# A change to a kernel

A Trainium2 kernel in raw Bass. Each change is traced through the code before it is run; then its result is given, and at the end why.

## The inputs

From the reference program:

~~~python
D_MODEL = 1024
BATCH = 1
SEQ = 512
DEPTH = 1
N_MEM = 256
EPS = 1e-6
GLA_HEADS = 4
GLA_DK = D_MODEL // (2 * GLA_HEADS)
GLA_DV = D_MODEL // GLA_HEADS
GLA_RANK = 16
GLA_GATE_NORM = 16.0
GLA_CHUNK = 64
DSA_HEADS = 8
DSA_KV_HEADS = 2
DSA_HD = D_MODEL // DSA_HEADS
IDX_HEADS = 8
IDX_DIM = 64
TOPK_MAX = 256
Q_BLOCK = 128
REL_BUCKETS = 32
REL_MAX_DIST = 128
X_HEADS = 4
X_HD = D_MODEL // X_HEADS
N_BRANCH = 3
SPLIT_SIZES = (
    GLA_HEADS * GLA_DK,
    GLA_HEADS * GLA_DK,
    GLA_HEADS * GLA_DV,
    GLA_RANK,
    GLA_HEADS * GLA_DV,
    DSA_HEADS * DSA_HD,
    DSA_KV_HEADS * DSA_HD,
    DSA_KV_HEADS * DSA_HD,
    IDX_HEADS * IDX_DIM,
    IDX_DIM,
    IDX_HEADS,
    DSA_HEADS * DSA_HD,
    X_HEADS * X_HD,
    X_HEADS * X_HD,
    N_BRANCH * D_MODEL,
)
W_IN_COLS = 11352
DEPTH_2 = 2
N_A_LAYERS = DEPTH_2 // 2
N_B_LAYERS = DEPTH_2 - N_A_LAYERS
HEAD_DIM = 64
ROPE_THETA = 10000.0
MLSTM_HEADS = 4
MLSTM_DQK = MLSTM_DV // 2
MLSTM_CHUNK = 64
def setup_inputs(seed=0):
    out = dict(first_inputs(seed))
    for name, value in second_inputs(seed + 1).items():
        if name != "x":
            out[name + "_2"] = value
    return out
def setup_inputs(seed=0):
    import zlib
    import numpy as np
    out = dict(_drawn_inputs(seed))
    spreads = {}
    factors = {'g_mem': 5.444,
     'g_mem_2': 3.64,
     'sinks_b_2': 27.334,
     'b_gla_a': 3.147,
     'g_gla': 2.872,
     'g_mlstm_out_2': 3.06,
     'g_kv_2': 8.0}
    for name, (base, spread) in spreads.items():
        noise = np.random.default_rng([zlib.crc32(name.encode()), seed]).standard_normal(out[name].shape)
        drawn = base * np.exp(spread * noise) if base else spread * noise
        out[name] = __import__('jax').numpy.asarray(drawn.astype(out[name].dtype))
    for name, factor in factors.items():
        out[name] = (out[name] * factor).astype(out[name].dtype)
    return out
~~~

## The kernel

This version passes the check below. Parts that the changes do not touch are left out, as marked.

~~~python
import math
from contextlib import ExitStack
import numpy as np
import concourse.bass as bass
from concourse import mybir
F32 = mybir.dt.float32
F32R = mybir.dt.float32r
I32 = mybir.dt.int32
U32 = mybir.dt.uint32
ALU = mybir.AluOpType
ACT = mybir.ActivationFunctionType
AX = mybir.AxisListType
P = 128
D = 1024
T = 512
NT = T // P
KT = D // P
C = 256
M = 256
# ... lines 20 to 25 left out
X_H, X_HD = 4, 256
ML_H, ML_DK, ML_DV = 4, 96, 192
# ... lines 28 to 41 left out
V_PRE, V_MEM, V_GLA, V_MIX0, V_FFN0, V_KV, V_MIX1, V_FFN1, V_MEM0, V_MEM1 = (
# ... lines 43 to 45 left out
V_COLS = V_ALL + DSA_H
# ... lines 47 to 111 left out
class Waits:
    def __init__(self, eng, chain):
        self.eng, self.chain, self.at, self.links = eng, chain, {}, 0
    def next(self, sem, by=1):
        self.at[sem.name] = self.at.get(sem.name, 0) + by
        self.eng.wait_ge(sem, self.at[sem.name])
# ... lines 118 to 121 left out
def build(nc, stream, x_in, mem_in, mem2_in, consts, cols, gposts, wup, gmlb, pos_in, line, out):
    ctx = ExitStack()
    with ctx:
# ... lines 125 to 128 left out
            def place(tensor, at, shape, dt=F32):
                with ExitStack() as inner:
                    if at:
                        inner.enter_context(nc.sbuf_tensor(f"before_{tensor}", [P, int(at * 256)], F32))
                    return inner.enter_context(nc.sbuf_tensor(tensor, shape, dt))
# ... lines 134 to 139 left out
        K = sb("K", [P, K_ALL])
        V = sb("V", [P, V_COLS])
        gpost = sb("gpost", [P, D])
        small = sb("small", [P, 512])
        place, close = region("H", 32)
        hhi = place("hhi", 0, [P, KT, T], F32R)
        hlo = place("hlo", 16, [P, KT, T], F32R)
# ... lines 147 to 150 left out
        xp2 = place("xp2", 0, [P, MEM_H, NT, M])
        xpt2 = [place("xpt2a", 16, [P, 2, 2, T]), place("xpt2b", 0, [P, 2, 2, T])]
        mo = place("mo", 28, [P, 2, T])
        close()
        place, close = region("XR", 16)
        X = place("X", 0, [P, NT, D])
# ... lines 157 to 162 stand in the diff
        ylo = place("ylo", 16, [P, KT, T], F32R)
        merged = place("merged", 32, [P, KT, T])
        dhi = place("dhi", 64, [P, KT, T], F32R)
        dlo = place("dlo", 80, [P, KT, T], F32R)
        xn = place("xn", 64, [P, NT, D])
        xn_merged = place("xn_merged", 32, [P, NT, D])
# ... lines 169 to 188 left out
        zbuf = place("zbuf", 32, [P, KT, T])
        gsq = place("gsq", 28, [P, KT, P])
# ... lines 191 to 199 left out
        xq = place("xq", 48, [P, 8, T])
        mk = place("mk", 64, [P, 8, M])
        mv = place("mv", 72, [P, 2, D])
        xo = place("xo", 80, [P, 8, T])
        memx = place("memx", 64, [P, 2, D])
        memxa = place("memxa", 0, [P, 2, D])
# ... lines 206 to 213 stand in the diff
        lk = place("lk", 40, [P, ML_H, T])
        lv = place("lv", 48, [P, NT, ML_H, ML_DV + 1])
        lo = place("lo", 61, [P, NT, 768])
        mq = place("mq", 73, [P, 2, T])
        gT = place("gT", 81, [P, T])
        Lb = place("Lb", 83, [P, ML_H, T])
        at = place("at", 8, [P, NT, T])
        hm = place("hm", 16, [P, NT, ML_H, ML_DV])
        yahi = place("yahi", 32, [P, KT, T], F32R)
        yalo = place("yalo", 0, [P, KT, T], F32R)
        ljunk = place("ljunk", 94, [P, ML_DV])
        gmb = place("gmb", 91, [P, 768])
        bhi = place("bhi", 0, [P, KT, T], F32R)
        blo = place("blo", 16, [P, KT, T], F32R)
# ... lines 228 to 246 left out
        PS = ctx.enter_context(nc.psum_tensor("PS", [P, 8, 512], F32))
        low = slice(IDX_D, BIAS_ROW + 1)
        ident = K[:, K_ID:K_ID + P]
# ... lines 250 to 285 left out
        def logit_banks(u):
            return 2 * (u % 2) + (4 if u < 2 else 0)
# ... lines 288 to 290 left out
        S = {}
# ... lines 292 to 298 left out
        pair_free = [sem(f"pair_free{p}") for p in range(2)]
# ... lines 300 to 313 left out
        def _(pe):
# ... lines 315 to 321 left out
            def slot_begin():
                pe.wait_ge(lo_ready[n % 2], n // 2 + 1)
                if m >= 2:
                    pe.wait_ge(pair_free[m % 2], m // 2)
            def gemm_features(hi, lo, groups=(0, P), tokens=T, arrival=None, between=None):
                nonlocal n, m
                slot_begin()
                p = n % 2
                for g, c in enumerate(groups):
                    for i, k in enumerate(row_order(m) if arrival is normed else range(KT)):
                        if between and i % 4 == 0:
                            between(g, i // 4)
                        if arrival and g == 0:
                            arrival(i)
                        last = three(PS[:, 2 * (m % 2) + g, 0:tokens], i, KT,
                                     (whi[:, p, k, c:c + P], wlo[:, p, k, c:c + P]), (hi[:, k, :], lo[:, k, :]))
                last.then_inc(slot_used[p], 1)
                n, m = n + 1, m + 1
            def gemm_tokens(hi, lo, width=C, tiles=NT, arrival=None, between=None):
# ... lines 341 to 372 left out
            def stored():
                for b in range(2):
                    pe.wait_ge(pair_free[b], (m + 1 - b) // 2)
            def all_but_last_stored():
                pe.wait_ge(pair_free[m % 2], m // 2)
            def turn_normed(src, ready):
                stored()
                tiles = src.shape[1]
                for t in range(tiles):
                    w.next(ready)
                    for k in row_order(m):
                        last = nc.tensor.transpose(PS[:, k, t * P:t * P + P], src[:, t, k * P:k * P + P], ident)
                        if t == tiles - 1:
                            last.then_inc(S["norm_turned"], 1)
                w.next(S["hlo_ready"], 2)
            def normed(i):
                if i >= 2:
                    w.next(S["hlo_ready"])
            def attention(units, logits, turn, values, slot=None):
                for u in range(-2, units + 1):
                    if u + 2 < units:
                        if u >= 0:
                            w.next(S["p_exp"])
                        logits(u + 2, logit_banks(u + 2)).then_inc(S["lg_psum"], 1)
# ... lines 397 to 399 left out
                    if 0 <= u < units:
# ... lines 401 to 403 left out
                        turn(u).then_inc(S["p_turned"], 1)
                    if u >= 1:
# ... lines 406 to 409 left out
                        values(u - 1).then_inc(S["pv_psum"], 1)
                w.next(S["p_exp"], 2)
                w.next(S["o_copied"])
            def memory_pairs(q_, slot=None):
                def logits(u):
                    b = 0 if u else 4
                    for t in range(NT):
                        for i in range(2):
                            r = slice(MEM_HD * i, MEM_HD * i + MEM_HD)
                            last = nc.tensor.matmul(PS[:, b + 2 * i + t // 2, (t % 2) * C:(t % 2) * C + M],
                                                    q_[r, u, t * P:t * P + P], mk2[r, u, :], start=True, stop=True)
                            if t == NT - 1:
                                last.then_inc(S["lg_psum"], 1)
                def turn(h):
                    b = (0 if h // 2 else 4) + 2 * (h % 2)
                    w.next(S["p_norm"])
                    for j in range(2):
                        for t in range(NT):
                            last = nc.tensor.transpose(PS[:, b + j, t * P:t * P + P], xp2[:, h, t, j * P:j * P + P], ident)
                    last.then_inc(S["p_turned"], 1)
                def values(u):
                    w.next(S["pt_ready"], 2)
                    for j in range(2):
                        for i in range(2):
                            h = 2 * u + i
                            last = nc.tensor.matmul(PS[MEM_HD * i:MEM_HD * i + MEM_HD, 0 if u else 4, :],
                                                    mv2[:, j, h * MEM_HD:h * MEM_HD + MEM_HD], xpt2[u][:, i, j, :],
                                                    start=(j == 0), stop=(j == 1))
                    last.then_inc(S["pv_psum"], 1)
                logits(0)
                if slot:
                    slot()
                stored()
                logits(1)
                for h in range(3):
                    turn(h)
                values(0)
                turn(3)
# ... lines 448 to 474 stand in the diff
                        w.next(S["relu_ready"])
# ... lines 476 to 483 stand in the diff
                    gemm_features(yhi, ylo, arrival=None if c else arrival)
            pe.wait_ge(S["ident_loaded"], 16)
            turn_normed(xn, S["xn_ready"])
            gemm_features(hhi, hlo, groups=(0,), arrival=normed)
            gemm_features(hhi, hlo)
            pe.wait_ge(S["tables_loaded"], 16)
            pe.wait_ge(pair_free[0], 1)
            for t in range(NT):
                nc.tensor.transpose(PS[:, 4, t * 32:t * 32 + 32], spT[IDX_D:IDX_D + 32, t * P:t * P + P],
                                    ident[IDX_D:IDX_D + 32, IDX_D:IDX_D + 32])
            nc.tensor.matmul(PS[0:DSA_H, 5, 0:384], relb_v, hot, start=True, stop=True).then_inc(S["iw_turned"], 1)
            gemm_features(hhi, hlo)
# ... lines 496 to 543 left out
            def gla_tile(t):
# ... lines 545 to 550 left out
                if t + 1 < NT:
                    pe.wait_ge(pair_free[m % 2], m // 2)
# ... lines 553 to 597 left out
            def logits(u):
                pair_, qt = u // NT, u % NT
                if u:
                    w.next(S["lg_ready"])
                if qt == 0:
                    pe.wait_ge(pair_free[query_slot[pair_] % 2], query_slot[pair_] // 2 + 1)
                for i in range(2):
                    last = nc.tensor.matmul(PS[:, 4 + i, 0:(qt + 1) * P], dq[:, 2 * pair_ + i, qt * P:qt * P + P],
                                            dk[:, pair_ // 2, 0:(qt + 1) * P], start=True, stop=True)
                last.then_inc(S["lg_psum"], 1)
            def turn(u):
                w.next(S["p_norm"])
                if u:
                    w.next(S["o_copied"])
                for i in range(2):
                    for b in range(u % NT + 1):
                        last = nc.tensor.transpose(PS[:, 6 + i, b * P:b * P + P], lg[:, u % 2, i, b * P:b * P + P], ident)
                last.then_inc(S["p_turned"], 1)
            def values(u):
                kv, qt = u // NT // 2, u % NT
                w.next(S["pt_ready"])
                if u == 0:
                    pe.wait_ge(pair_free[value_slot % 2], value_slot // 2 + 1)
                for i in range(2):
                    for b in range(qt + 1):
                        last = nc.tensor.matmul(PS[:, 6, i * P:i * P + P], dv[:, b, kv * P:kv * P + P], pt[:, i, b, :],
                                                start=(b == 0), stop=(b == qt))
                last.then_inc(S["pv_psum"], 1)
            def units(first):
                def at(g, late):
                    u = first + g
                    if late:
                        values(u)
                    else:
                        turn(u)
                        if u + 1 < 4 * NT:
                            logits(u + 1)
                return at
            query_slot, value_slot = [m + 1, m + 3, m + 5, m + 7], m + 2
            gemm_features(hhi, hlo)
            gemm_features(hhi, hlo)
            gemm_tokens(hhi, hlo, between=lambda t: logits(0) if t == 2 else None)
            for c in range(7):
                gemm_features(hhi, hlo, between=units(2 * c))
# ... lines 642 to 663 stand in the diff
                    w.next(S["y_lo"])
            project(dhi, dlo, pair_split)
            def feed_forward():
                nonlocal n, m
                turn_normed(xn, S["xn_ready"])
                h0 = w.at[S["hlo_ready"].name]
                w.at[S["hlo_ready"].name] += 6
# ... lines 671 to 675 left out
                with pe.Fori(0, FFT // 2) as i:
                    for p, g, kk, mm in ((a, ga, ka, ma), (b, gb, kb, mb)):
                        pe.wait_ge(lo_ready[p], i + (kk + 1))
                        pe.wait_ge(pair_free[g], i + mm)
                        for j in range(2):
                            for at_, k in enumerate(order):
                                if p == a and j == 0 and at_ >= 2:
                                    pe.wait_ge(S["hlo_ready"], h0 + at_ - 1)
# ... lines 684 to 794 left out
            def logits(h, bank):
                place_, kv = SWA_ORDER.index(h), h // 3
                r = slice(SW_HD * (kv % 2), SW_HD * (kv % 2) + SW_HD)
                for t in range(NT):
                    k0 = max(t - 1, 0) * P
                    o0 = 0 if t else P
                    last = nc.tensor.matmul(PS[:, bank + t // 2, (t % 2) * C + o0:(t % 2) * C + C],
                                            qrT[r, place_ // 2, t * P:t * P + P], krT[r, kv // 2, k0:t * P + P], start=True, stop=True)
                return last
            def turn(h):
                for j in range(7):
                    t, b = (j + 1) // 2, (j + 1) % 2
                    last = nc.tensor.transpose(PS[:, 4 + j // 4, (j % 4) * P:(j % 4) * P + P], slg[:, h % 3, t, b * P:b * P + P], ident)
                return last
            def values(h):
                kv = h // 3
                ro = slice(SW_HD * (h % 2), SW_HD * (h % 2) + SW_HD)
                for t in range(NT):
                    for b in range(0 if t else 1, 2):
                        last = nc.tensor.matmul(PS[ro, 6, t * P:t * P + P], sv[:, t + b - 1, kv * SW_HD:(kv + 1) * SW_HD],
                                                spt[:, h % 2, 2 * t + b - 1, :], start=(b == (0 if t else 1)), stop=(b == 1))
                return last
# ... lines 817 to 822 left out
        def _(act):
            w = Waits(act, S["act_chain"])
            n = m = 0
            def copy(out_, in_, scale=1.0, func=ACT.Copy):
                return nc.scalar.activation(out_, in_, func, scale=scale)
# ... lines 828 to 839 left out
            def taken(instruction):
                nonlocal n, m
                instruction.then_inc(pair_free[m % 2], 1)
# ... lines 843 to 846 left out
            def store_features(dst, c, scale=1.0, tokens=T):
                computed()
                taken(copy(dst[:, 2 * c:2 * c + 2, :], pair()[:, :, 0:tokens], scale))
# ... lines 850 to 852 left out
            def passed(splits=True):
                nonlocal n, m
                if splits:
                    split(n + 2)
                n, m = n + 1, m + 1
            def row_root(src, junk, t, out_, signal):
                w.link(nc.scalar.activation(junk[:, t], src[:, t], ACT.Square, accum_out=ss[:, out_ + t:out_ + t + 1]))
                nc.scalar.activation(root[:, out_ + t:out_ + t + 1], ss[:, out_ + t:out_ + t + 1], ACT.Sqrt, bias=epsv,
                                     scale=1.0 / D).then_inc(S[signal], 1)
# ... lines 862 to 868 left out
            def memory_roots(src, junk, loads):
                row_roots(src, junk, 2, 8, lambda t: act.wait_ge(S["mem_loaded"], 16 * loads), "mem_root")
            def upper(gain, hi, ks=None):
                for k in ks or row_order(m):
                    w.next(S["norm_turned"])
                    copy(hi[:, k, :], PS[:, k, 0:hi.shape[2]], V[:, gain + k:gain + k + 1]).then_inc(S["hhi_ready"], 1)
# ... lines 875 to 901 left out
            def project(junk):
                root_table()
                for c in range(3):
                    computed()
                    o_squares(c, pair_tokens(), junk)
                    passed()
                last_slot(4, junk, o_mix, True)
            def output_part(src, c, dst):
                copy(dst, src[:, 2 * c:2 * c + 2, :]).then_inc(S["y_hi"], 1)
# ... lines 911 to 913 left out
            def z_products(o):
                for c in range(4):
                    computed()
                    taken(copy(ztmp[:, :, :], pair(), func=ACT.Silu))
                    output_upper(o, c)
# ... lines 919 to 928 stand in the diff
                    taken(copy(gsig[:, :, :], pair(), func=ACT.Sigmoid))
                    passed()
                    if last:
                        w.next(S["merged_ready"])
                        copy(dhi[:, 2 * c:2 * c + 2, :], merged[:, 2 * c:2 * c + 2, :]).then_inc(S["y_hi"], 1)
            def attention(units, exps, turned, output, beside=None, slot=None):
                for u in range(-2, units + 1):
                    if 0 <= u < units:
                        w.next(S["p_turned"])
                        turned(u).then_inc(S["pt_ready"], 1)
                        if beside and u < 3:
                            beside(u)
                    if u + 2 < units:
                        w.next(S["lg_ready"])
                        exps(u + 2).then_inc(S["p_exp"], 1)
                    if slot and u == -1:
                        slot()
                    if u >= 1:
                        w.next(S["pv_psum"])
                        output(u - 1).then_inc(S["o_copied"], 1)
                w.next(S["o_copied"], units)
            def row_exps(p, b, h):
                for t in range(NT):
# ... lines 952 to 961 stand in the diff
                def exps(h):
                    w.next(S["lg_ready"])
                    row_exps(xp2[:, h], bank(h), h).then_inc(S["p_exp"], 1)
                def turned(h):
                    w.next(S["p_turned"])
                    copy(xpt2[h // 2][:, h % 2], PS[:, bank(h):bank(h) + 2, :]).then_inc(S["pt_ready"], 1)
                    if beside and h < 3:
                        beside(h)
                def output(u):
                    w.next(S["pv_psum"])
                    copy(dst[:, u, :], PS[:, 0 if u else 4, :]).then_inc(S["o_copied"], 1)
                exps(0)
                exps(1)
                if slot:
                    slot()
# ... lines 977 to 1062 left out
            def exps(u):
# ... lines 1064 to 1068 left out
                last.then_inc(S["p_exp"], 1)
            def turned(u):
                w.next(S["p_turned"])
                blocks = u % NT + 1
                copy(pt[:, :, 0:blocks, :], PS[:, 6:8, 0:blocks * P].rearrange("p i (b q) -> p i b q", q=P)).then_inc(S["pt_ready"], 1)
            def output(u):
                w.next(S["pv_psum"])
                heads, qt = 2 * (u // NT), u % NT
                copy(do[:, heads:heads + 2, qt * P:(qt + 1) * P], PS[:, 6, 0:2 * P].rearrange("p (i q) -> p i q", i=2))\
                    .then_inc(S["o_copied"], 1)
            def z_store():
                computed()
                taken(copy(ztmp[:, :, :], pair(), func=ACT.Silu))
            store_features(dk, 0)
            store_features(dq, 0, DSA_HD ** -0.5)
            exps(0)
            for u in range(4 * NT):
# ... lines 1086 to 1088 left out
                elif u in (2, 6, 10):
                    store_features(dq, (u + 2) // 4, DSA_HD ** -0.5)
                elif u % 2 == 0:
                    z_store()
                if u in (5, 9, 13):
                    output_upper(do, (u - 5) // 4)
                if u + 1 < 4 * NT:
                    exps(u + 1)
# ... lines 1097 to 1112 stand in the diff
                nonlocal n, m
                upper(gain, hhi)
                split(n + 1)
                sg, su = n % 2, (n + 1) % 2
                kg, ku = n // 2, (n + 1) // 2
                pg = m % 2
                r0 = w.at.get(S["ffn_a"].name, 0)
                with act.Fori(0, FFT // 2) as i:
                    act.wait_ge(slot_used[sg], i + (kg + 1))
                    copy(fs[:, :, :], PS[:, 2 * pg:2 * pg + 2, :], func=ACT.Silu).then_inc(pair_free[pg], 1)
# ... lines 1123 to 1145 left out
            for c in range(4):
# ... lines 1147 to 1149 left out
                dst = (lq if c < 2 else lk)[0:ML_DK, 2 * (c % 2):2 * (c % 2) + 2, :]
# ... lines 1151 to 1178 left out
            nc.scalar.activation(root[:, 0:16], ss[:, 0:16], ACT.Sqrt, bias=epsv, scale=1.0 / ML_DV).then_inc(S["hm_root"], 1)
# ... lines 1180 to 1188 left out
            for before, ks in ((0, row_order(m)[:2]), (2, row_order(m)[2:])):
                split_before = w.at[S["norm_turned"].name] + before
                upper(V_KV, hhi, ks)
                for i, k in enumerate(ks):
                    act.wait_ge(S["hlo_ready"], split_before + i + 1)
                    copy(bhi[:, k, :], PS[:, k, :], V[:, V_MIX1 + k:V_MIX1 + k + 1]).then_inc(S["hhi_ready"], 1)
# ... lines 1195 to 1225 left out
            attention(SW_H, exps, lambda h: copy(spt[:, h % 2], PS[:, 4:6, :].rearrange("p b (j q) -> p (b j) q", q=P)[:, 0:7, :]),
                      output, slot=memory_slots)
# ... lines 1228 to 1232 left out
        def _(dve):
# ... lines 1234 to 1244 left out
            def passed(count=1):
                nonlocal n, m
                for _ in range(count):
                    split(n + 2)
                    n, m = n + 1, m + 1
            def stored():
                for b in range(2):
                    dve.wait_ge(pair_free[b], (m + 1 - b) // 2)
            def norm_rows(t, src, dst, at_, roots, signal):
                w.next(roots)
                w.link(V_.reciprocal(rstd[:, at_ + t:at_ + t + 1], root[:, at_ + t:at_ + t + 1]))
                V_.tensor_scalar(dst[:, t], src[:, t], rstd[:, at_ + t:at_ + t + 1], None, ALU.mult).then_inc(signal, 1)
            def norm_memory(memory):
                for t in range(2):
                    norm_rows(t, memory, memory, 8, S["mem_root"], S["memn_ready"])
            def lower(gain, hi, lo, ks=None):
                for k in ks or row_order(m):
                    w.next(S["hhi_ready"])
                    V_.scalar_tensor_tensor(lo[:, k, :], PS[:, k, 0:hi.shape[2]], V[:, gain + k:gain + k + 1],
                                            hi[:, k, :], ALU.mult, ALU.subtract).then_inc(S["hlo_ready"], 1)
# ... lines 1265 to 1270 left out
            def last_slot(o, normed, bank, more):
                nonlocal n
                w.link(V_.tensor_reduce(first_mean, part[:, :, 0:3], AX.X, ALU.add))
                V_.tensor_scalar(first_mean, first_mean, 1.0 / D, EPS, ALU.mult, ALU.add).then_inc(S["o_sum"], 1)
                for t in range(NT):
                    w.next(S["o_sq"])
                    V_.tensor_tensor(o[:, t, 3 * C:], PS[:, bank + t, 0:C], gpost[:, 3 * C:], ALU.mult).then_inc(S["last_free"], 1)
# ... lines 1278 to 1280 left out
                    V_.scalar_tensor_tensor(X[:, t], o[:, t], rstd[:, t:t + 1], X[:, t], ALU.mult, ALU.add).then_inc(S["x_new"], 1)
# ... lines 1282 to 1286 left out
            def project(loads, normed):
                dve.wait_ge(S["gpost_loaded"], 16 * loads)
                for c in range(3):
                    take_output(o_mix, c, pair().rearrange("p b (u c) -> p (b u) c", u=2), pair_free[m % 2])
                    passed()
                stored()
                last_slot(o_mix, normed, 4, True)
            def output_part(src, c, hi, lo_):
                w.next(S["y_hi"])
                V_.tensor_tensor(lo_, src[:, 2 * c:2 * c + 2, :], hi, ALU.subtract).then_inc(S["y_lo"], 1)
            def output_lower(o, c):
                output_part(o, c, yhi[:, 2 * c:2 * c + 2, :], ylo[:, 2 * c:2 * c + 2, :])
            def z_products(o):
                for c in range(4):
                    oc = o[:, 2 * c:2 * c + 2, :]
                    dve.wait_ge(pair_free[m % 2], m // 2 + 1)
# ... lines 1303 to 1313 stand in the diff
                    dve.wait_ge(slot_used[n % 2], n // 2 + 1)
                    V_.tensor_tensor(gprod[:, :, :], pair(), gsig[:, :, :], ALU.mult).then_inc(pair_free[m % 2], 1)
                    dve.wait_ge(pair_free[m % 2], m // 2 + 1)
                    last = V_.tensor_tensor(mc, mc, gprod[:, :, :], ALU.add)
                    if branch == 2:
# ... lines 1319 to 1321 left out
                    passed()
                    if branch == 2:
                        w.next(S["y_hi"])
                        V_.tensor_tensor(dlo[:, 2 * c:2 * c + 2, :], mc, dhi[:, 2 * c:2 * c + 2, :], ALU.subtract)\
                            .then_inc(S["y_lo"], 1)
            def scale(u, p, count, sink=False):
                w.next(S["p_exp"])
                sums, r = psum_[:, u % 2, 0:count], prec[:, u % 2, 0:count]
                if sink:
                    w.link(V_.tensor_tensor(r, sums, esink[:, u % 2, :], ALU.add))
                    sums = r
                w.link(V_.reciprocal(r, sums))
                V_.tensor_tensor(p, p, r.unsqueeze(2).broadcast_to([P, count, p.shape[2]]), ALU.mult).then_inc(S["p_norm"], 1)
            def attention(units, p, count, peaks, sink=False, slot=0):
                for u in range(units + 1):
                    if u >= 3:
                        w.next(S["p_turned"])
                    if u < units:
                        w.next(S["lg_psum"])
                        peaks(u).then_inc(S["lg_ready"], 1)
                    if u and not (slot and u == 2):
                        scale(u - 1, p(u - 1), count, sink)
                    if slot and u == 1:
                        scale(1, p(1), count, sink)
                        passed(slot)
                w.next(S["p_turned"], 2)
# ... lines 1348 to 1355 stand in the diff
                        w.next(S["lg_psum"])
                        row_peaks(h, (0 if u else 4) + 2 * (h % 2)).then_inc(S["lg_ready"], 1)
                    for h in (2 * u, 2 * u + 1):
                        scale(h, xp2[:, h], NT)
                    if u == 0:
                        passed(slot)
                if beside:
                    for c in range(3):
                        beside(c)
                w.next(S["p_turned"], MEM_H)
            def index_sum(qt, half):
                score = seen(qt)
                for h in range(4 * half, 4 * half + 4):
                    w.next(S["relu_ready"])
                    r_, iw = relu[:, h % 4, 0:(qt + 1) * P], iwt[:, qt, h:h + 1]
                    if h == 0:
                        last = V_.tensor_scalar(score, r_, iw, None, ALU.mult)
# ... lines 1373 to 1391 left out
            V_.tensor_scalar(iwt, PS[:, 4, 0:128].rearrange("p (t c) -> p t c", t=NT)[:, :, 16:24],
                             IDX_H ** -0.5, IDX_D ** -0.5, ALU.mult, ALU.mult).then_inc(S["special_ready"], 1)
# ... lines 1394 to 1411 left out
            for h in range(GLA_H):
# ... lines 1413 to 1418 left out
                V_.tensor_tensor(gq[:, h, :], gq[:, h, :], up, ALU.mult).then_inc(S["gk_ready"], 1)
# ... lines 1420 to 1456 left out
            def z_gain(c):
                for v in range(2):
                    V_.scalar_tensor_tensor(go[:, 2 * c + v, :], go[:, 2 * c + v, :], V[:, V_GLA + v:V_GLA + v + 1],
                                            zbuf[:, 2 * c + v, :], ALU.mult, ALU.mult).then_inc(S["z_gain"], 1)
# ... lines 1461 to 1471 left out
            for h in range(GLA_H):
                w.next(S["z_gain"], 2)
                gh = go[:, 2 * h:2 * h + 2, :]
                V_.tensor_tensor(gh, gh, PS[:, 4 + h, :].unsqueeze(1).broadcast_to([P, 2, T]), ALU.mult).then_inc(S["z_prod"], 1)
# ... lines 1476 to 1480 left out
            for c in range(4):
                gate = m - 4
                dve.wait_ge(pair_free[gate % 2], gate // 2 + 1)
                dve.wait_ge(slot_used[n % 2], n // 2 + 1)
                V_.tensor_tensor(merged[:, 2 * c:2 * c + 2, :], pair(), gsig4[:, c], ALU.mult).then_inc(pair_free[m % 2], 1)
# ... lines 1486 to 1489 left out
            def peaks(u):
                heads, qt = 2 * (u // NT), u % NT
# ... lines 1492 to 1498 left out
                V_.tensor_reduce(nmax[:, u % 2, 0:2], l_, AX.X, ALU.max, negate=True).then_inc(S["lg_ready"], 1)
            def spread(u):
                scale(u, lg[:, u % 2, :, 0:(u % NT + 1) * P], 2)
            def z_product(c):
                oc = do[:, 2 * c:2 * c + 2, :]
                w.next(S["o_copied"], 4)
                dve.wait_ge(pair_free[z_slot[c] % 2], z_slot[c] // 2 + 1)
                V_.tensor_tensor(oc, oc, ztmp[:, :, :], ALU.mult).then_inc(S["z_prod"], 1)
            z_slot = [m + 3, m + 5, m + 7, m + 8]
            passed()
            peaks(0)
            spread(0)
            for u in range(4 * NT):
# ... lines 1512 to 1515 left out
                if u % 2 == 0:
                    passed()
                if u + 1 < 4 * NT:
                    spread(u + 1)
                if u in (5, 9, 13):
                    output_lower(do, (u - 5) // 4)
# ... lines 1522 to 1531 stand in the diff
            def feed_forward(gain, loads, more=True):
                nonlocal n, m
                lower(gain, hhi, hlo)
                split(n + 1)
                sg, su = n % 2, (n + 1) % 2
                kg, ku = n // 2, (n + 1) // 2
                pg, pu, mg = m % 2, (m + 1) % 2, m // 2
                r0 = w.at.get(S["ffn_hi"].name, 0)
                with dve.Fori(0, FFT // 2) as i:
                    dve.wait_ge(hi_ready[sg], i + (kg + 2))
                    V_.tensor_tensor(wlo[:, sg], raw[:, sg], whi[:, sg], ALU.subtract).then_inc(lo_ready[sg], 1)
                    dve.wait_ge(pair_free[pg], i + (mg + 1))
                    dve.wait_ge(slot_used[su], i + (ku + 1))
                    V_.tensor_tensor(fa[:, :, :], PS[:, 2 * pu:2 * pu + 2, :], fs[:, :, :], ALU.mult).then_inc(pair_free[pu], 1)
                    dve.wait_ge(pair_free[pu], i + ((m + 1) // 2 + 1))
# ... lines 1547 to 1551 left out
                    V_.tensor_tensor(wlo[:, su], raw[:, su], whi[:, su], ALU.subtract).then_inc(lo_ready[su], 1)
# ... lines 1553 to 1573 left out
            V_.tensor_tensor(lgt, PS[:, 4, 0:32].rearrange("p (t g) -> p t g", t=NT),
                             V[:, V_BG:V_BG + 8].unsqueeze(1).broadcast_to([P, NT, 8]), ALU.add).then_inc(S["gate_soft"], 1)
            w.next(S["gate_abs"])
            V_.tensor_scalar(lgt, lgt, SOFTCAP, None, ALU.mult).then_inc(S["gate_exp"], 1)
            w.next(S["la_exp"])
            V_.scalar_tensor_tensor(lgf, lgt[:, :, 4:8], 0.0, lex, ALU.min, ALU.subtract).then_inc(S["logf_ready"], 1)
# ... lines 1580 to 1625 left out
            for k in range(6):
                w.next(S["y_hi"])
                V_.tensor_tensor(yalo[:, k, :], PS[:, 4 + k % 4, :], yahi[:, k, :], ALU.subtract).then_inc(S["y_lo"], 1)
# ... lines 1629 to 1673 left out
            def peaks(h):
                b, ps_ = h % 2, PS[:, logit_banks(h):logit_banks(h) + 2, :].rearrange("p b (u c) -> p (b u) c", u=2)
# ... lines 1676 to 1686 left out
        def _(pool):
# ... lines 1688 to 1704 left out
                .then_inc(S["tbias_loaded"], 16)
            gain(0)
            for qt in range(1, NT):
                w.next(S["relu_used"], IDX_H)
                diagonal = seen(qt)[:, qt * P:qt * P + P]
# ... lines 1710 to 1717 stand in the diff
            gain(2)
            gain(3)
            w.next(S["rope_turned"])
            pool.dma_start(memxb[:, :, :], mem2_in.rearrange("(t p) d -> p t d", p=P)).then_inc(S["mem_loaded"], 16)
            gain(4)
        @block.sync
        def _(sp):
            for t in range(NT):
                sp.dma_start(X[:, t, :], x_in[t * P:t * P + P, :]).then_inc(S[f"x_loaded{t}"], 16)
                if t == 0:
                    sp.dma_start(V[:, :], cols).then_inc(S["vectors_loaded"], 16)
                    sp.dma_start(K[:, 0:P], consts[:, 0:P]).then_inc(S["ident_loaded"], 16)
            sp.dma_start(raw[:, 0, :, 0:P], stream[0, 0].rearrange("p (k c) -> p k c", k=KT)[:, :, 0:P]).then_inc(raw_ready[0], 16)
# ... lines 1731 to 1782 left out
        for name, row, tiles, column, width, place in pieces:
# ... lines 1784 to 1786 left out
    for at, v in ((V_PRE, a["g_pre"][0]), (V_MEM, a["g_mem"][0]), (V_GLA, a["g_gla"][0]),
                  (V_MIX0, a["g_mix_pre_2"][0]), (V_FFN0, a["g_ffn_pre_2"][0]), (V_KV, a["g_kv_2"]),
                  (V_MIX1, a["g_mix_pre_2"][1]), (V_FFN1, a["g_ffn_pre_2"][1]),
                  (V_MEM0, a["g_mem_2"][0]), (V_MEM1, a["g_mem_2"][1])):
# ... lines 1791 to 1815 left out
~~~

## The check

Each version is built for the chip and then run in the instruction-level simulator with its race detector on. The run must end, and the outputs must be finite and agree with the reference within bounds. A version can fail by a data race, a semaphore race, a deadlock, NaN or inf, wrong values, a read of memory that it has not written, or a refusal by the build. The simulator fills memory that was never written with NaN and refuses most reads of bytes that still belong to an earlier tile.

## Change 1, to the kernel above

~~~diff
--- before.py
+++ after.py
@@ -157,6 +157,10 @@
         maskt = place("maskt", 0, [P, sum(MASK_COLS)])
         linet = place("linet", 5, [DSA_H, 384])
         tbias = place("tbias", 8, [P, DSA_H, C])
+        cmhi = place("cmhi", 0, [P, KT, M], F32R)
+        cmlo = place("cmlo", 8, [P, KT, M], F32R)
+        xp = place("xp", 0, [P, 2, NT, M])
+        xpt = place("xpt", 8, [P, 2, 2, T])
         close()
         place, close = region("R", 99)
         yhi = place("yhi", 0, [P, KT, T], F32R)
@@ -206,8 +210,6 @@
         memj = place("memj", 72, [P, 2, D])
         mhi = place("mhi", 0, [P, KT, M], F32R)
         mlo = place("mlo", 8, [P, KT, M], F32R)
-        xp = place("xp", 16, [P, 3, NT, M])
-        xpt = place("xpt", 0, [P, 2, 2, T])
         mk2 = place("mk2", 77, [P, 2, M])
         mv2 = place("mv2", 79, [P, 2, M])
         lq = place("lq", 32, [P, ML_H, T])
@@ -448,27 +450,32 @@
                 values(1)
                 w.next(S["p_exp"], MEM_H)
                 w.next(S["o_copied"], 2)
-            def cross_attention(heads, parts, values_, slot=None):
-                def logits(h, b):
-                    ps_ = parts(h)
+            def cross_head(h, query):
+                def logits():
+                    pe.wait_ge(pair_free[query % 2], query // 2 + 1)
+                    if h:
+                        w.next(S["p_exp"])
                     for t in range(NT):
-                        for i, (q_, k_, (rows, kt)) in enumerate(ps_):
-                            last = nc.tensor.matmul(PS[:, b + t // 2, (t % 2) * C:(t % 2) * C + M],
-                                                    q_[rows, kt, t * P:t * P + P], k_[rows, kt, :],
-                                                    start=(i == 0), stop=(i == len(ps_) - 1))
-                    return last
-                def turn(h):
+                        for i in range(2):
+                            last = nc.tensor.matmul(PS[:, 4 + t // 2, (t % 2) * C:(t % 2) * C + M], xq[:, 2 * h + i, t * P:t * P + P],
+                                                    mk[:, 2 * h + i, :], start=(i == 0), stop=(i == 1))
+                    last.then_inc(S["lg_psum"], 1)
+                def turn():
+                    w.next(S["p_norm"])
+                    if h:
+                        w.next(S["o_copied"])
                     for j in range(2):
                         for t in range(NT):
-                            last = nc.tensor.transpose(PS[:, 4 + j, t * P:t * P + P], xp[:, h % 3, t, j * P:j * P + P], ident)
-                    return last
-                def values(h):
+                            last = nc.tensor.transpose(PS[:, 6 + j, t * P:t * P + P], xp[:, h % 2, t, j * P:j * P + P], ident)
+                    last.then_inc(S["p_turned"], 1)
+                def values():
+                    w.next(S["pt_ready"])
                     for v in range(2):
                         for j in range(2):
-                            last = nc.tensor.matmul(PS[:, 6 + v, :], values_[:, j, h * X_HD + v * P:h * X_HD + v * P + P],
+                            last = nc.tensor.matmul(PS[:, 6 + v, :], mv[:, j, h * X_HD + v * P:h * X_HD + v * P + P],
                                                     xpt[:, h % 2, j, :], start=(j == 0), stop=(j == 1))
-                    return last
-                attention(heads, logits, turn, values, slot)
+                    last.then_inc(S["pv_psum"], 1)
+                return logits, turn, values
             def index_scores(qt, half):
                 for h in range(4 * half, 4 * half + 4):
                     if qt > 1 or half:
@@ -476,8 +483,10 @@
                     r = slice(IDX_D * (h % 2), IDX_D * (h % 2) + IDX_D)
                     nc.tensor.matmul(PS[:, 4 + h % 4, 0:(qt + 1) * P], iq[r, h // 2, qt * P:qt * P + P], ikT[r, 0:(qt + 1) * P],
                                      start=True, stop=True).then_inc(S["idx_psum"], 1)
-            def merge(beside=None, arrival=None):
+            def merge(beside=None, arrival=None, ahead=None):
                 for c in range(4):
+                    if c == 3 and ahead:
+                        ahead()
                     gemm_features(hhi, hlo, between=beside if c == 0 else None)
                     if c == 0 and not arrival:
                         w.next(S["y_lo"], 4)
@@ -642,22 +651,41 @@
             def dsa_part(k):
                 if k % 2 == 0:
                     w.next(S["y_lo"])
-            merge(units(14), dsa_part)
+            def turn_memory():
+                w.next(S["o_copied"])
+                w.next(S["lg_ready"])
+                w.next(S["p_exp"], 4 * NT)
+                for t in range(2):
+                    w.next(S["memn_ready"])
+                    for k in range(KT):
+                        last = nc.tensor.transpose(PS[:, 4 + k % 4, k // 4 * C + t * P:k // 4 * C + t * P + P],
+                                                   memx[:, t, k * P:k * P + P], ident)
+                        if t:
+                            last.then_inc(S["norm_turned"], 1)
+            merge(units(14), dsa_part, turn_memory)
+            w.next(S["hlo_ready"], KT)
+            for c in range(4):
+                gemm_features(cmhi, cmlo, tokens=M)
+            for c in range(4):
+                gemm_tokens(cmhi, cmlo, tiles=2)
+            heads = [cross_head(h, m + h) for h in range(X_H)]
+            def cross_steps(c):
+                def at(g, late):
+                    q = 2 * g + late
+                    if q == 1 and c < X_H:
+                        heads[c][0]()
+                    if q == 0 and c:
+                        heads[c - 1][1]()
+                    if q == 2 and c:
+                        heads[c - 1][2]()
+                return at
+            gemm_features(hhi, hlo)
+            for c in range(X_H + 1):
+                gemm_features(hhi, hlo, between=cross_steps(c))
+            w.next(S["p_exp"])
             w.next(S["o_copied"])
-            w.next(S["lg_ready"])
-            w.next(S["p_exp"], 4 * NT)
-            turn_normed(memx, S["memn_ready"])
-            for c in range(4):
-                gemm_features(mhi, mlo, tokens=M, arrival=None if c else normed)
-            for c in range(4):
-                gemm_tokens(mhi, mlo, tiles=2)
-            for c in range(3):
-                gemm_features(hhi, hlo)
-            all_but_last_stored()
-            cross_attention(X_H, lambda h: [(xq, mk, (slice(0, P), 2 * h + i)) for i in range(2)], mv,
-                            lambda: gemm_features(hhi, hlo))
-            for c in range(4):
-                gemm_features(hhi, hlo)
+            gemm_features(hhi, hlo)
+            gemm_features(hhi, hlo)
             merge()
             def pair_split(i):
                 if i % 2 == 0:
@@ -919,10 +947,12 @@
             def output_upper(o, c):
                 w.next(S["z_prod"])
                 copy(yhi[:, 2 * c:2 * c + 2, :], o[:, 2 * c:2 * c + 2, :]).then_inc(S["y_hi"], 1)
-            def merge(last=False, beside=None):
+            def merge(last=False, beside=None, ahead=None):
                 for c in range(4):
                     if c == 2 and beside:
                         beside()
+                    if c == 3 and ahead:
+                        ahead()
                     computed()
                     if c:
                         act.wait_ge(pair_free[(m + 1) % 2], (m + 1) // 2)
@@ -952,10 +982,22 @@
                     last = nc.scalar.activation(p[:, t, :], PS[:, b + t // 2, (t % 2) * C:(t % 2) * C + C], ACT.Exp,
                                                 bias=nmax[:, h % 2, t:t + 1], accum_out=psum_[:, h % 2, t:t + 1])
                 return last
-            def cross_attention(heads, dst, slot=None):
-                attention(heads, lambda h: row_exps(xp[:, h % 3], logit_banks(h), h),
-                          lambda h: copy(xpt[:, h % 2], PS[:, 4:6, :]),
-                          lambda h: copy(dst[:, 2 * h:2 * h + 2, :], PS[:, 6:8, :]), slot=slot)
+            def upper_memory():
+                w.next(S["norm_turned"], KT)
+                for k in range(KT):
+                    if k >= 4:
+                        act.wait_ge(S["hlo_ready"], w.at[S["norm_turned"].name] - KT + k - 3)
+                    copy(cmhi[:, k, :], PS[:, 4 + k % 4, k // 4 * C:k // 4 * C + C], V[:, V_MEM + k:V_MEM + k + 1])\
+                        .then_inc(S["hhi_ready"], 1)
+            def cross_exps(h):
+                w.next(S["lg_ready"])
+                row_exps(xp[:, h % 2], 4, h).then_inc(S["p_exp"], 1)
+            def cross_turned(h):
+                w.next(S["p_turned"])
+                copy(xpt[:, h % 2], PS[:, 6:8, :]).then_inc(S["pt_ready"], 1)
+            def cross_output(h):
+                w.next(S["pv_psum"])
+                copy(xo[:, 2 * h:2 * h + 2, :], PS[:, 6:8, :]).then_inc(S["o_copied"], 1)
             def memory_pairs(dst, beside=None, slot=None):
                 def bank(h):
                     return (0 if h // 2 else 4) + 2 * (h % 2)
@@ -1097,16 +1139,27 @@
                 output(u)
             w.next(S["o_copied"], 4 * NT)
             output_upper(do, 3)
-            merge(beside=lambda: memory_roots(memx, memj, 1))
-            upper(V_MEM, mhi)
+            merge(beside=lambda: memory_roots(memx, memj, 1), ahead=upper_memory)
             for c in range(4):
                 store_features(mk, c, tokens=M)
             for c in range(4):
                 store_tokens(mv, c, tiles=2)
-            for c in range(3):
-                store_features(xq, c, X_HD ** -0.5)
-            cross_attention(X_H, xo, slot=lambda: store_features(xq, 3, X_HD ** -0.5))
-            z_products(xo)
+            store_features(xq, 0, X_HD ** -0.5)
+            cross_exps(0)
+            for h in range(X_H):
+                if h + 1 < X_H:
+                    store_features(xq, h + 1, X_HD ** -0.5)
+                else:
+                    z_store()
+                cross_turned(h)
+                if h + 1 < X_H:
+                    cross_exps(h + 1)
+                cross_output(h)
+            w.next(S["o_copied"], X_H)
+            output_upper(xo, 0)
+            for c in range(1, 4):
+                z_store()
+                output_upper(xo, c)
             merge(last=True)
             project(junk1)
             def feed_forward(gain, more=True):
@@ -1303,11 +1356,13 @@
                     V_.tensor_tensor(oc, oc, ztmp[:, :, :], ALU.mult).then_inc(S["z_prod"], 1)
                     passed()
                     output_lower(o, c)
-            def merge(branch, beside=None):
+            def merge(branch, beside=None, ahead=None):
                 nonlocal n, m
                 for c in range(4):
                     if c == 2 and beside:
                         beside()
+                    if c == 3 and ahead:
+                        ahead()
                     mc = merged[:, 2 * c:2 * c + 2, :]
                     dve.wait_ge(pair_free[m % 2], m // 2 + 1)
                     passed()
@@ -1348,8 +1403,15 @@
             def row_peaks(h, b):
                 return V_.tensor_reduce(nmax[:, h % 2, :], PS[:, b:b + 2, :].rearrange("p b (u c) -> p (b u) c", u=2),
                                         AX.X, ALU.max, negate=True)
-            def cross_attention(heads, slot):
-                attention(heads, lambda h: xp[:, h % 3], NT, lambda h: row_peaks(h, logit_banks(h)), slot=slot)
+            def lower_memory():
+                for k in range(KT):
+                    w.next(S["hhi_ready"])
+                    V_.scalar_tensor_tensor(cmlo[:, k, :], PS[:, 4 + k % 4, k // 4 * C:k // 4 * C + C], V[:, V_MEM + k:V_MEM + k + 1],
+                                            cmhi[:, k, :], ALU.mult, ALU.subtract).then_inc(S["hlo_ready"], 1)
+            def cross_softmax(h):
+                w.next(S["lg_psum"])
+                row_peaks(h, 4).then_inc(S["lg_ready"], 1)
+                scale(h, xp[:, h % 2], NT)
             def memory_pairs(beside=None, slot=0):
                 for u in range(2):
                     for h in (2 * u, 2 * u + 1):
@@ -1522,10 +1584,13 @@
             z_product(3)
             output_lower(do, 3)
             w.next(S["p_turned"], 4 * NT)
-            merge(1, lambda: norm_memory(memx))
-            lower(V_MEM, mhi, mlo)
-            passed(11)
-            cross_attention(X_H, 1)
+            merge(1, lambda: norm_memory(memx), lower_memory)
+            passed(9)
+            for h in range(X_H):
+                cross_softmax(h)
+                if h + 1 < X_H:
+                    passed()
+            w.next(S["p_turned"], X_H)
             w.next(S["o_copied"], X_H)
             z_products(xo)
             merge(2)
@@ -1710,8 +1775,9 @@
                 pool.affine_select(out=diagonal, in_=diagonal, pattern=[[-1, P]], compare_op=ALU.is_ge, fill=HIDDEN,
                                    base=0, channel_multiplier=1).then_inc(S["score_masked"], 1)
             w.next(S["o_copied"], 4 * NT)
+            pool.dma_start(memx[:, :, :], mem_in.rearrange("(t p) d -> p t d", p=P)).then_inc(S["mem_loaded"], 16)
+            w.next(S["o_copied"], X_H)
             pool.dma_start(X[:, :, :], x_in.rearrange("(t p) d -> p t d", p=P)).then_inc(S["x_again"], 16)
-            pool.dma_start(memx[:, :, :], mem_in.rearrange("(t p) d -> p t d", p=P)).then_inc(S["mem_loaded"], 16)
             gain(1)
             pool.dma_start(memxa[:, :, :], mem2_in.rearrange("(t p) d -> p t d", p=P)).then_inc(S["mem_loaded"], 16)
             pool.dma_start(gmb[:, :], gmlb.broadcast_to([P, 768])).then_inc(S["gml_loaded"], 16)
~~~

### Trace

1. Hunks in order.
   - Placement: `cmhi`, `cmlo`, `xp`, `xpt` enter region XR. `xp` drops from three buffers to two.
   - PE: `cross_head` replaces `cross_attention`. Logits use banks 4,5; turn and values use 6,7.
   - PE: `merge` gains `ahead`, `turn_memory` fills banks 4-7, and the main order is rewritten.
   - ACT: `merge` gains `ahead`; `upper_memory`, `cross_exps`, `cross_turned` and `cross_output` are added with a new order.
   - DVE: `merge` gains `ahead`; `lower_memory` and `cross_softmax` are added; `passed(11)` becomes `passed(9)` plus three.
   - Pool: the `memx` load comes first, then an `o_copied` wait of X_H, then the `X` load.

2. Space. XR is 16 KiB. `cmhi` is 8*256*4 = 8 KiB at 0 and `cmlo` is 8 KiB at 8. `xp` is 2*4*256*4 = 8 KiB at 0 and `xpt` is 2*2*512*4 = 8 KiB at 8. All fit exactly. `xp` lies on `cmhi`, `xpt` on `cmlo`, and both lie on `X`, `maskt` and `tbias`.

3. Are banks 4-7 free at `turn_memory`? In the DSA, `logits` takes `lg_ready` for u=1..15 and `turn` takes `o_copied` for u=1..15, so one of each remains. `turn_memory` takes one each and sixteen `p_exp`. Banks 4,5 are then released by DVE, and 6,7 by ACT. The gemms keep to banks 0-3.

4. Layout: feature k goes to bank 4+k%4, column (k//4)*256+t*128. k=0 gives bank 4 columns 0..255, k=4 gives bank 4 columns 256..511, k=7 gives bank 7 columns 256..511. `upper_memory` and `lower_memory` read the same slices.

5. Do ACT and DVE meet in one bank? The Trainium skill's PSUM page makes two engines in one bank and quadrant a collision, reads included. ACT first waits for all eight `norm_turned`, so PE is out. For k=4 ACT waits `hlo_ready` >= base+1, meaning DVE finished k=0. For k=7 it waits base+4. DVE k waits for the k-th `hhi_ready`, after ACT's own read. The base equates the `norm_turned` and `hlo_ready` counts, as the kv code's `split_before` does; each turned feature yields one lower part. Closed.

6. Could the c=3 `ahead` block in a cycle? PE reaches it after both c=2 gemms, whose weights were split when c=1 passed. It then needs two `memn_ready`, given by DVE before its c=2 work. That needs `mem_root`, from ACT before its c=2 work, and `mem_loaded`, which needs only the sixteen DSA `o_copied`. ACT and DVE finish c=2 from gemms already issued and then exchange `hhi_ready` and `hlo_ready`. No cycle.

7. Old bytes under `cmhi` and `cmlo`: the passing version already let a DMA overwrite all of XR after sixteen `o_copied`. ACT writes after producing those; DVE writes after `hhi_ready` from ACT. PE takes `w.next(S["hlo_ready"], KT)` before the memory gemms, eight counts replacing the former 2+6. `mk` is stored over `memx` only after a memory gemm, which follows every transpose of `memx`.

8. Slot accounting, with q the first query slot. Memory takes eight slots. Then PE has 1+5+2 = 8 gemms: four queries and four z slots, the same stream order as 3+1+4. `heads` is built with m = q, so head h waits for slot q+h, which stores `xq` features 2h,2h+1. DVE passes 9 (memory plus slot q), then three, then z: twelve as before. ACT stores `xq` 0..3 and then z.

9. First trip. Slot q+1 holds logits 0 at step 1, waiting for ACT's store of slot q, which is already computable. ACT `cross_exps(0)` needs DVE's peak, and DVE needs `lg_psum`. PE finishes q+1 without waiting for more. In q+2, turn 0 waits `p_norm`; logits 1 waits the store of q+1 and `p_exp` 0; values 0 waits `pt_ready`, which ACT gives after storing q+1. The lower weights of q+2 come from DVE's pass of slot q, before any softmax.

10. Middle and last trips. Slot q+3 weights need DVE's pass after softmax 0; q+4 after softmax 1, whose logits are in q+2; q+5 after softmax 2, logits in q+3. Softmax 3 uses logits in q+4. Turn 3 and values 3 are in q+5, which needs only that third pass and ACT's matching upper split. ACT's z store waits for q+4 only. DVE then waits `p_turned` and `o_copied`, both from q+5. Slot q+6 needs DVE's pass in z product 0, for which ACT has stored z. ACT's `output_upper(xo, 0)` precedes the next z store. No wait points forward.

11. Bank reuse. Logits h waits `p_exp` h-1; that exp followed DVE's `lg_ready`, so both readers left 4,5. Turn h waits `o_copied` h-1, and values h waits `pt_ready` h, so 6,7 are handed over each time. Totals on PE: `p_exp` 3+1, `o_copied` 3+1. The two accumulation groups in a logits bank run one after another, so a later start clears only finished sums' bits.

12. Is two-deep `xp` enough? `cross_exps(2)` writes `xp[0]` after `cross_turned(1)`, beyond turn 0. `xpt[0]` is rewritten by `cross_turned(2)` after ACT took `pv_psum` 0. `psum_` and `nmax` slot 0 are reused only after `scale(0)`, ordered by `lg_ready` 1 and 2 for `psum_` and by `p_exp` 0 for `nmax`. `xp` over `cmhi`: `cross_exps(0)` follows slot q, which follows all memory gemms.

13. Does `ztmp` overlap live cross data? Its placement is left out. The new z store occurs before values 3 has read `mv`, at 72-80, so only a `ztmp` there, in `xo` or in `xpt` would hurt. When slot q+4 is done, `xq` and `mk` have had their last reads. In the old order `ztmp` coexisted with `xo`, `yhi`, `ylo` and `merged`. Nothing printed places it over `mv`; it stays a small open risk.

14. Pool: `memx` keeps its old condition. The `X` load waits for twenty `o_copied`; the last follows values 3, the final reader of `xpt`, and every turn of `xp`. The second `mem_loaded` increment comes after ACT's wait for 16. `x_again`'s consumer is unprinted, but it belongs to the later projection.

15. Forecast: the riskiest access is the DVE and ACT sharing of banks 4-7 for two features each, closed by `act.wait_ge(S["hlo_ready"], ... + k - 3)`. Next is the `X` load over `xpt`, closed by `w.next(S["o_copied"], X_H)`. No fault is found; the unseen `ztmp` placement is the remaining doubt. The version should pass.

Verdict before the run: it passes the check (chance of passing: 83 in 100).

### Result

The version passed the check. It also gave the right result on a Trainium2 chip.

## Why change 1 passed

A near version failed with a data race:

~~~text
PsumBankConflict: PSUM bank conflict (core 0): Activation READ(PS) and the earlier PE WRITE(PS) both use PSUM bank 4, partitions 0-31, and nothing orders them: the earlier instruction is PE instruction #2570 and engine Activation is only synchronized with PE instructions through #2566.
Prior Instruction I-2853 :  PE Matmult out=[dt.float32@PS_set+2432:[[4096, 128], [1, 128]]] in=[dt.float32@K_set:[[1440, 128], [1, 128]], dt.float32@memx_set+1536:[[2048, 128], [1, 128]]] start_tensor_calc=True stop_tensor_calc=True is_transpose=True tile_size=(128, 128) tile_position=(0, 0)  update:S[norm_turned]++1
[cut]
~~~

From that version to this one:

~~~diff
--- before.py
+++ after.py
@@ -984,8 +984,8 @@
                 return last
             def upper_memory():
+                w.next(S["norm_turned"], KT)
                 for k in range(KT):
-                    w.next(S["norm_turned"])
                     if k >= 4:
-                        act.wait_ge(S["hlo_ready"], w.at[S["norm_turned"].name] - 4)
+                        act.wait_ge(S["hlo_ready"], w.at[S["norm_turned"].name] - KT + k - 3)
                     copy(cmhi[:, k, :], PS[:, 4 + k % 4, k // 4 * C:k // 4 * C + C], V[:, V_MEM + k:V_MEM + k + 1])\
                         .then_inc(S["hhi_ready"], 1)
~~~

The easiest place to break was banks 4-7, where `turn_memory` puts two features in each bank: k=0 and k=4 both go to bank 4, and `norm_turned` rises per feature. The version keeps PE apart from ACT with `w.next(S["norm_turned"], KT)` before the first `copy`, so all eight features are turned before ACT reads a bank.

The near version waited for one `norm_turned` per k. Its message shows PE writing `PS_set+2432` from `memx_set+1536`. That is 4*512+384, bank 4 column 384, and 1024+4*128, so t=1, k=4. ACT was synchronized only through #2566, four transposes before #2570, hence k=0. Its read is likely the k=0 `copy`, at columns 0..255 of the same bank. Different columns do not help: the Trainium skill's PSUM page says to guard by bank and quadrant.

Both versions compute the same `hlo_ready` threshold, base+k-3, so that rewrite only preserves the ACT/DVE order: k=4 waits for DVE's k=0, k=7 for its k=3. DVE reads follow `hhi_ready`, hence the full turn as well.

Later handovers hold through `p_exp` on banks 4,5 and `pt_ready` and `o_copied` on banks 6,7.

The trace in hindsight. The forecast was right. Step 5 decided it: "ACT first waits for all eight `norm_turned`, so PE is out". Step 15 credits only the `hlo_ready` wait for the riskiest banks, although the near run shows that the KT-count wait is the one that mattered.

Step 10 is false in "needs only that third pass and ACT's matching upper split": slot q+5 also needs the `pair_free` count for ACT's store of q+3, and turn 3 inside it takes `p_norm` from softmax 3. Both come from earlier work, so no cycle follows.

Step 2 is wrong in "both lie on `X`, `maskt` and `tbias`": `xp` at 0-8 lies on `X`, `linet` and `maskt`, while `xpt` at 8-16 lies on `X` and `tbias`. Step 13's "only" list omits `xp`, whose buffer 1 is still to be read by turn 3 when the new z store runs.

Step 5's equal-count base and step 13's `ztmp` placement rested on left-out lines, as did step 14's `x_again` consumer. The passing result settles these doubts for this version.

To carry over. When a producer packs two features into the same quadrants of one PSUM bank, signals per feature and writes the second without waiting for the first's readers, check that the first reader on another engine waits for the last write into that bank, not only for its own feature's signal.
